# Down projection of the gated feed-forward cut into four column pieces instead of three, with its PSUM bank counts, waits and final output schedule adapted

A Trainium2 kernel in raw Bass, reviewed for correctness before it was run.

## The reference

~~~python
import math
import jax, jax.numpy as jnp
from jax import lax
import numpy as np
D_MODEL = 1024
BATCH = 1
SEQ = 1024
DEPTH = 1
DEC_BATCH = 8
DEC_SEQ = 4
PAST_LEN = 256
PAGE_SIZE = 128
MIX_WIDTH = D_MODEL
ATTN_WIDTH = MIX_WIDTH // 2
REC_WIDTH = MIX_WIDTH - ATTN_WIDTH
A_HEADS = 4
A_HD = ATTN_WIDTH // (2 * A_HEADS)
A_VD = 2 * A_HD
R_HEADS = 4
R_DK = REC_WIDTH // R_HEADS
R_DV = REC_WIDTH // R_HEADS
REC_CHUNK = 64
N_BUCKETS = 32
MAX_DISTANCE = 128
D_FF = ((8 * D_MODEL // 3 + 127) // 128) * 128
CONV_W = 3
Q_BLOCK = 128
EPS = 1e-6
IN_COLS = 3 * ATTN_WIDTH + 4 * REC_WIDTH
SPLITS = [ATTN_WIDTH, 2 * ATTN_WIDTH, 3 * ATTN_WIDTH,
          3 * ATTN_WIDTH + REC_WIDTH, 3 * ATTN_WIDTH + 2 * REC_WIDTH, 3 * ATTN_WIDTH + 3 * REC_WIDTH]
kernel_name = 'hymba_diffattn_hgrn2_convglu_step'
def rms_norm(x, g):
    xf = x.astype(jnp.float32)
    y = xf * lax.rsqrt(jnp.mean(xf * xf, axis=-1, keepdims=True) + EPS)
    return (y * g.astype(jnp.float32)).astype(x.dtype)
def rel_bucket(q_pos, k_pos):
    n = jnp.maximum(q_pos[:, None] - k_pos[None, :], 0)
    max_exact = N_BUCKETS // 2
    nf = jnp.maximum(n, 1).astype(jnp.float32)
    large = max_exact + (jnp.log(nf / max_exact) / math.log(MAX_DISTANCE / max_exact)
                         * (N_BUCKETS - max_exact)).astype(jnp.int32)
    large = jnp.minimum(large, N_BUCKETS - 1)
    return jnp.where(n < max_exact, n, large)
def diff_attn_block(q, k, v, q_pos, k_pos, rel_bias, lam):
    s = jnp.einsum('bqhmd,bkhmd->bhmqk', q, k).astype(jnp.float32) * (A_HD ** -0.5)
    bias = jnp.transpose(rel_bias.astype(jnp.float32)[rel_bucket(q_pos, k_pos)], (2, 0, 1))
    mask = k_pos[None, :] <= q_pos[:, None]
    s = jnp.where(mask, s + bias[None, :, None], -jnp.inf)
    p = jax.nn.softmax(s, axis=-1)
    a = p[:, :, 0] - lam * p[:, :, 1]
    return jnp.einsum('bhqk,bkhv->bqhv', a.astype(v.dtype), v)
def attn_prompt(q, k, v, rel_bias, lam):
    B, T = q.shape[0], q.shape[1]
    nqb = T // Q_BLOCK
    pos = jnp.arange(T, dtype=jnp.int32)
    qb = jnp.moveaxis(q.reshape(B, nqb, Q_BLOCK, A_HEADS, 2, A_HD), 1, 0)
    pb = pos.reshape(nqb, Q_BLOCK)
    ob = lax.map(lambda a: diff_attn_block(a[0], k, v, a[1], pos, rel_bias, lam), (qb, pb))
    return jnp.moveaxis(ob, 0, 1).reshape(B, T, A_HEADS, A_VD)
def hgrn_chunk(S, q, logf, kk, v):
    L = q.shape[2]
    b = jnp.cumsum(logf, axis=2)
    causal = jnp.tril(jnp.ones((L, L), dtype=bool))
    diff = b[:, :, :, None, :] - b[:, :, None, :, :]
    dec = jnp.exp(jnp.where(causal[None, None, :, :, None], diff, -jnp.inf))
    A = jnp.einsum('bhtk,bhsk,bhtsk->bhts', q, kk, dec)
    o = jnp.einsum('bhts,bhsv->bhtv', A, v) + jnp.einsum('bhtk,bhkv->bhtv', q * jnp.exp(b), S)
    b_last = b[:, :, -1:, :]
    S_new = jnp.exp(b_last[:, :, 0, :])[..., None] * S + jnp.einsum('bhsk,bhsv->bhkv', kk * jnp.exp(b_last - b), v)
    return S_new, o
def hgrn_mixer(rq, rf, ri, rg, S0, lb, g_norm, chunk):
    B, T = rq.shape[0], rq.shape[1]
    f = lb + (1.0 - lb) * jax.nn.sigmoid(rf.astype(jnp.float32))
    logf = jnp.log(f)
    kk = 1.0 - f
    heads = lambda t: t.astype(jnp.float32).reshape(B, T, R_HEADS, -1).transpose(0, 2, 1, 3)
    nC = T // chunk
    to_chunks = lambda t: jnp.moveaxis(t.reshape(B, R_HEADS, nC, chunk, t.shape[-1]), 2, 0)
    xs = (to_chunks(heads(rq)), to_chunks(heads(logf)), to_chunks(heads(kk)), to_chunks(heads(ri)))
    S_fin, o = lax.scan(lambda S, a: hgrn_chunk(S, *a), S0.astype(jnp.float32), xs)
    o = jnp.moveaxis(o, 0, 2).reshape(B, R_HEADS, T, R_DV).transpose(0, 2, 1, 3)
    o = rms_norm(o, g_norm) * jax.nn.silu(rg.astype(jnp.float32).reshape(B, T, R_HEADS, R_DV))
    return o.reshape(B, T, REC_WIDTH).astype(rq.dtype), S_fin.astype(S0.dtype)
def project(h, w, qk_g):
    B, T = h.shape[0], h.shape[1]
    z = h @ w
    aq, ak, av, rq, rf, ri, rg = jnp.split(z, SPLITS, axis=-1)
    aq = rms_norm(aq.reshape(B, T, A_HEADS, 2, A_HD), qk_g[0])
    ak = rms_norm(ak.reshape(B, T, A_HEADS, 2, A_HD), qk_g[1])
    av = av.reshape(B, T, A_HEADS, A_VD)
    return aq, ak, av, rq, rf, ri, rg
def mixer_out(o_attn, o_rec, subln, lam_init, w_out):
    B, T = o_attn.shape[0], o_attn.shape[1]
    oa = (rms_norm(o_attn, subln) * (1.0 - lam_init)).reshape(B, T, ATTN_WIDTH)
    return jnp.concatenate([oa, o_rec.astype(oa.dtype)], axis=-1) @ w_out
def conv_ffn(h, buf, w_gate, w_up, conv_w, conv_b, w_down):
    T = h.shape[1]
    a = h @ w_gate
    ext = jnp.concatenate([buf.astype(a.dtype), a], axis=1)
    c = conv_b + sum(conv_w[j] * ext[:, j:j + T] for j in range(CONV_W))
    y = (jax.nn.silu(c) * (h @ w_up)) @ w_down
    return y, ext[:, -(CONV_W - 1):]
def setup_inputs(seed: int = 0) -> dict:
    key = jax.random.key(seed)
    ks = jax.random.split(key, 24)
    n_pages = PAST_LEN // PAGE_SIZE
    used = DEC_BATCH * n_pages
    n_phys = used + max(1, used // 4)
    nrm = lambda k, s, sc: jax.random.normal(k, s, jnp.float32) * sc
    page_table = jax.random.permutation(ks[0], n_phys)[:used].reshape(DEC_BATCH, n_pages).astype(jnp.int32)
    return {
        'x_prompt': nrm(ks[1], (BATCH, SEQ, D_MODEL), 1.0),
        'x_sample': nrm(ks[2], (DEC_BATCH, DEC_SEQ, D_MODEL), 1.0),
        'cache_k': nrm(ks[3], (DEPTH, n_phys, PAGE_SIZE, A_HEADS, 2, A_HD), 1.0),
        'cache_v': nrm(ks[4], (DEPTH, n_phys, PAGE_SIZE, A_HEADS, A_VD), 1.0),
        'page_table': page_table,
        'state_hgrn': nrm(ks[5], (DEPTH, DEC_BATCH, R_HEADS, R_DK, R_DV), 0.3),
        'state_conv': nrm(ks[6], (DEPTH, DEC_BATCH, CONV_W - 1, D_FF), 1.0),
        'rel_bias': nrm(ks[7], (N_BUCKETS, A_HEADS), 0.5),
        'norm1_g': 1.0 + nrm(ks[8], (DEPTH, D_MODEL), 0.02),
        'w_in': nrm(ks[9], (DEPTH, D_MODEL, IN_COLS), D_MODEL ** -0.5),
        'qk_norm_g': 1.0 + nrm(ks[10], (DEPTH, 2, 2, A_HD), 0.02),
        'lambda_qk': nrm(ks[11], (DEPTH, 4, A_HD), 0.1),
        'subln_g': 1.0 + nrm(ks[12], (DEPTH, A_VD), 0.02),
        'hgrn_lb': nrm(ks[13], (DEPTH + 1, REC_WIDTH), 0.1),
        'hgrn_onorm_g': 1.0 + nrm(ks[14], (DEPTH, R_DV), 0.02),
        'w_out': nrm(ks[15], (DEPTH, MIX_WIDTH, D_MODEL), MIX_WIDTH ** -0.5),
        'norm2_g': 1.0 + nrm(ks[16], (DEPTH, D_MODEL), 0.02),
        'w_gate': nrm(ks[17], (DEPTH, D_MODEL, D_FF), D_MODEL ** -0.5),
        'w_up': nrm(ks[18], (DEPTH, D_MODEL, D_FF), D_MODEL ** -0.5),
        'conv_w': nrm(ks[19], (DEPTH, CONV_W, D_FF), CONV_W ** -0.5),
        'conv_b': nrm(ks[20], (DEPTH, D_FF), 0.01),
        'w_down': nrm(ks[21], (DEPTH, D_FF, D_MODEL), D_FF ** -0.5),
    }
def reference(x_prompt, x_sample, cache_k, cache_v, page_table, state_hgrn, state_conv, rel_bias,
              norm1_g, w_in, qk_norm_g, lambda_qk, subln_g, hgrn_lb, hgrn_onorm_g, w_out,
              norm2_g, w_gate, w_up, conv_w, conv_b, w_down):
    xp, xs = x_prompt, x_sample
    Bp, Tp = xp.shape[0], xp.shape[1]
    Bs, Ts = xs.shape[0], xs.shape[1]
    past_len = page_table.shape[1] * cache_k.shape[2]
    lb_all = jnp.cumsum(jax.nn.softmax(hgrn_lb.astype(jnp.float32), axis=0), axis=0)
    kp_l, vp_l, hp_l, cp_l, ks_l, vs_l, hs_l, cs_l = [], [], [], [], [], [], [], []
    for l in range(DEPTH):
        lam_init = 0.8 - 0.6 * math.exp(-0.3 * l)
        lp = lambda_qk[l].astype(jnp.float32)
        lam = jnp.exp(jnp.sum(lp[0] * lp[1])) - jnp.exp(jnp.sum(lp[2] * lp[3])) + lam_init
        lb = lb_all[l]
        h = rms_norm(xp, norm1_g[l])
        aq, ak, av, rq, rf, ri, rg = project(h, w_in[l], qk_norm_g[l])
        o_att = attn_prompt(aq, ak, av, rel_bias, lam)
        s0 = jnp.zeros((Bp, R_HEADS, R_DK, R_DV), xp.dtype)
        o_rec, S_p = hgrn_mixer(rq, rf, ri, rg, s0, lb, hgrn_onorm_g[l], REC_CHUNK)
        xp = xp + mixer_out(o_att, o_rec, subln_g[l], lam_init, w_out[l])
        buf0 = jnp.zeros((Bp, CONV_W - 1, D_FF), xp.dtype)
        y, cbuf_p = conv_ffn(rms_norm(xp, norm2_g[l]), buf0, w_gate[l], w_up[l], conv_w[l], conv_b[l], w_down[l])
        xp = xp + y
        kp_l.append(ak); vp_l.append(av); hp_l.append(S_p); cp_l.append(cbuf_p)
        h = rms_norm(xs, norm1_g[l])
        aq, ak, av, rq, rf, ri, rg = project(h, w_in[l], qk_norm_g[l])
        past_k = cache_k[l][page_table].reshape(Bs, past_len, A_HEADS, 2, A_HD)
        past_v = cache_v[l][page_table].reshape(Bs, past_len, A_HEADS, A_VD)
        k_all = jnp.concatenate([past_k.astype(ak.dtype), ak], axis=1)
        v_all = jnp.concatenate([past_v.astype(av.dtype), av], axis=1)
        q_pos = past_len + jnp.arange(Ts, dtype=jnp.int32)
        k_pos = jnp.arange(past_len + Ts, dtype=jnp.int32)
        o_att = diff_attn_block(aq, k_all, v_all, q_pos, k_pos, rel_bias, lam)
        o_rec, S_s = hgrn_mixer(rq, rf, ri, rg, state_hgrn[l], lb, hgrn_onorm_g[l], Ts)
        xs = xs + mixer_out(o_att, o_rec, subln_g[l], lam_init, w_out[l])
        y, cbuf_s = conv_ffn(rms_norm(xs, norm2_g[l]), state_conv[l], w_gate[l], w_up[l], conv_w[l], conv_b[l], w_down[l])
        xs = xs + y
        ks_l.append(ak); vs_l.append(av); hs_l.append(S_s); cs_l.append(cbuf_s)
    return (xp, xs, jnp.stack(kp_l), jnp.stack(vp_l), jnp.stack(hp_l), jnp.stack(cp_l),
            jnp.stack(ks_l), jnp.stack(vs_l), jnp.stack(hs_l), jnp.stack(cs_l))
_drawn_inputs = setup_inputs
def setup_inputs(seed=0):
    import zlib
    import numpy as np
    out = dict(_drawn_inputs(seed))
    spreads = {}
    factors = {'qk_norm_g': 2.815,
     'subln_g': 5.941,
     'hgrn_onorm_g': 7.491,
     'norm2_g': 2.835,
     'conv_b': 8.0}
    for name, (base, spread) in spreads.items():
        noise = np.random.default_rng([zlib.crc32(name.encode()), seed]).standard_normal(out[name].shape)
        drawn = base * np.exp(spread * noise) if base else spread * noise
        out[name] = __import__('jax').numpy.asarray(drawn.astype(out[name].dtype))
    for name, factor in factors.items():
        out[name] = (out[name] * factor).astype(out[name].dtype)
    return out
~~~

## The kernel before

This version passed the check below.

Parts that the change does not touch are left out, as marked.

~~~python
import math
from contextlib import ExitStack
import numpy as np
import concourse.bass as bass
from concourse import mybir
F32 = mybir.dt.float32
F32R = mybir.dt.float32r
I32 = mybir.dt.int32
ALU = mybir.AluOpType
ACT = mybir.ActivationFunctionType
AX = mybir.AxisListType
P = 128
D = 1024
KC = D // P
T = 1024
NB = 8
TS = 4
NS = NB * TS
TT = T + NS
NT = T // P
NPC = 3
PW = TT // NPC
H = 4
HD = 64
FW = H * P
PARTS = 7
FF = 2816
FC = FF // P
PAST = 256
EPS = 1e-6
MASKED = -1.0e30
LEVELS = 8
SLEVELS = 3
LAM_INIT = 0.8 - 0.6 * math.exp(0.0)
N_BUCKETS, MAX_DISTANCE = 32, 128
BW = 3 * P
NK = PAST + NS
VECTORS = {"norm1_g": (0, KC), "norm2_g": (8, KC), "conv_w": (16, 3 * FC), "conv_b": (82, FC), "qk_norm_g": (104, 2),
           "subln_g": (106, 1), "hgrn_onorm_g": (107, 1), "hgrn_lb": (108, 2 * H)}
NVEC = 116
TABLES = 7
# ... lines 42 to 73 left out
def open_memory(nc, ctx, sems):
    def sb(name, shape, dt=F32):
        return ctx.enter_context(nc.sbuf_tensor(name, shape, dt))
    def ps(name, shape):
        return ctx.enter_context(nc.psum_tensor(name, shape, F32))
    def sem(name):
        sems.append(nc.alloc_semaphore(name))
# ... lines 81 to 88 left out
def split_weights(nc, ones, raw, hi, lo, link):
    link(nc.gpsimd.tensor_tensor(hi, raw, ones.rearrange("p (o c) -> p o c", o=1).broadcast_to(list(raw.shape)), ALU.mult))
    return nc.gpsimd.tensor_tensor(lo, raw, hi.bitcast(F32), ALU.subtract)
def split_product(nc, out, whi, wlo, hi, lo):
    chunks = hi.shape[1]
    for k in range(chunks):
# ... lines 95 to 98 left out
Q_POS, K_POS, V_POS, F_POS, G_POS, RQ_POS, RI_POS = range(PARTS)
COLUMNS = [0, 1, 2, 4, 6, 3, 5]
NCK = PARTS * H
ROOM = 26080
OA_AT, OR_AT, ACC_AT, AH_AT, SMALL_AT = 15168, 16192, 17632, 12288, 14400
HH_AT = ROOM
HL_AT = HH_AT + KC * TT
W_AT = HL_AT + KC * TT
CP_AT = W_AT + 3 * D
TOTAL_AT = CP_AT + 2 * TT
PLACED = TOTAL_AT + TT
TA_ORDER = ["v0", "v2", "k1", "a0", "a1", "a2", "a3", "a4", "a5", "kd0", "a6", "a7", "kd2", "ri0", "ri2"]
TB_ORDER = ["v1", "k0", "k2", "p0", "p1", "p2", "p3", "b4", "p4", "b5", "p5", "kd1", "b6", "p6", "b7", "p7", "ri1"]
L_USE = {0: 0, 1: 2, 2: 3, 3: 7, 4: 8, 5: 9, 6: 11, 7: 12}
SG_USE, U_USE, SO_USE, SU_USE, SA_USE, O_USE, SR_USE = 4, 5, 10, 13, 15, 17, 19
REC_PER = (11, 11)
HP = P // 2
# ... lines 116 to 123 left out
FIRST = NPC * NPC
# ... lines 125 to 132 left out
X_AT = [0, 1024, 2048, 3168, 4192, 5472, 7584, 8608, 9632]
RB_AT, HF_AT, W2_AT, SKEW_AT, LQ_AT = 10656, 11712, 12768, 15840, 17376
VROWS_AT, LPROD_AT, RELROW_AT, DIST_AT = 5216, 5344, 6528, 7040
SQK_AT, LNK_AT, OLD_SQ_AT = 4192, 7584, 3168
X_GROUP = [0, 1, 2, 3, 3, 3, 4, 4, 4]
X_LANDED = [32, 16, 16, 48, 48]
BATCH = 3
# ... lines 140 to 146 left out
def trunk(nc, io, keep, room, at):
    with ExitStack() as ctx:
# ... lines 149 to 153 left out
        Q, K, ZV = part(0, TT), part(1056, TT), part(2112, TT)
        KTOK, V = tiles(3168, NT + 1), tiles(4320, NT + 1)
        S1, S2 = part(5472, TT), part(6528, TT)
        RQ, KK, B, QD = part(7584, TT), part(8640, TT), part(9696, TT), part(10752, TT)
        KDT, RI = tiles(11808, NT + 1), tiles(12960, NT + 1)
        RG = part(14112, TT)
        OA = part(15168, T)
        OR = part(16192, TT)
        ST = tiles(17248, NT + 1)
        SIN = tiles(18400, NB)
        E = part(19424, 2 * T).rearrange("p (m t) -> p m t", m=2)
        near = part(21472, 4 * P).rearrange("p (m t) -> p m t", m=2)
        A, At = [part(21984, T), part(24032, T)], [part(23008, T), part(25056, T)]
        X = [part(19424 + j * TT, TT) for j in range(4)]
        AT = tiles(24032, NT)
        KDM = tiles(25056, NB)[0:NS]
# ... lines 170 to 172 left out
        SQK, LNK = part(SQK_AT, TT), part(LNK_AT, TT)
# ... lines 174 to 197 left out
        KT = [at(f"s_KT{j}", [P, H, PAST], HH_AT + 4096 + 1024 * j) for j in range(4)]
        V_ROOM = [at(f"s_V{j}", [P, 2, FW], HH_AT + 8192 + 1024 * j) for j in range(4)] + kp
        QZ = at("s_QZ", [P, NB, H, 32], HH_AT + 12288)
        OV = at("s_OV", [P, 2, FW], HH_AT + 13312)
        PT = at("s_PT", [P, 2, 2, P], HH_AT + 14336)
        sc = at("s_sc", [P, 2, NK], HH_AT + 14848)
        VN = at("s_VN", [NS, FW], HH_AT + 15424)
        PTN = at("s_PTN", [NS, 2, P], HH_AT + 15936)
# ... lines 206 to 223 left out
        ATS = sb("ATS", [NS, NS])
        zp = [ps(f"z_ps{b}", [P, 512]) for b in range(2)]
        S = ps("S", [P, 2, T])
        TA = ps("TA", [P, 512])
        TB = ps("TB", [P, 512])
# ... lines 229 to 304 left out
        with nc.Block() as block:
# ... lines 306 to 478 left out
            def _(pe):
                mm = nc.tensor.matmul
                ident = keep["ident"]
                def unit(h, pos, n):
# ... lines 483 to 485 left out
                    pe.wait_ge(z_free, k - 1)
                    split_product(nc, zp[k % 2][:, 0:PW], whi[ck % 2], wlo[ck % 2], hh[:, :, piece(n)], hl[:, :, piece(n)]).then_inc(z_ready, 1)
                def sums(h, i, n):
                    j = sums_of(h, i, n)
# ... lines 490 to 652 left out
                def turn_weights(g):
# ... lines 654 to 657 left out
                    nc.tensor.transpose(trs[g][:, P:2 * P], sc[:, g, P:2 * P], ident[:, :])
                    nc.tensor.transpose(trs[g][0:NS, 2 * P:3 * P], sc[:, g, PAST:NK], ident[:, :]).then_inc(pt_ready, 1)
                def sample_values(g):
                    pe.wait_ge(pt_free, g + 1)
# ... lines 662 to 869 left out
                pe.wait_ge(vec_in, 16 * len(VECTORS))
                nc.tensor.transpose(pvec, vrows, ident[0:NVEC, 0:NVEC]).then_inc(tab_ready, 1)
                token_scales(0)
                first_units(0, UNITS_0)
# ... lines 874 to 881 left out
            def _(act):
                a = nc.scalar.activation
                link = keep["act_chain"].of(act)
                def high(ck):
# ... lines 886 to 889 left out
                    elif ck > 4:
                        act.wait_ge(z_ready, NPC * (ck - 1))
                    a(whi[s][:, :, :], raw[s][:, :, :], ACT.Copy).then_inc(whi_ready, 1)
                def bank_of(k):
                    return first_z[k % NPC] if k < FIRST else zp[k % 2]
# ... lines 895 to 1182 left out
            def _(dve):
# ... lines 1184 to 1189 left out
                def weight_low(ck):
                    s = slot_of(ck)
                    dve.wait_ge(whi_ready, ck + 1)
                    v.tensor_tensor(wlo[s][:, :, :], raw[s][:, :, :], whi[s][:, :, :].bitcast(F32), ALU.subtract).then_inc(w_ready, 1)
                def from_a(h, name, dst, first, end):
                    rows = P if first < NT else NS
# ... lines 1196 to 1325 left out
                def output_gate(h):
                    gain = vector(keep, "hgrn_onorm_g")
                    dve.wait_ge(rg_ready, h + 1)
                    for half in range(2):
                        u = O_USE + half
                        part = slice(512 * half, 512 * half + 512)
                        dve.wait_ge(sqo_ready, 3 * h + 2 + half)
                        v.scalar_tensor_tensor(OR[:, part], rec[u % 2], gain, RG[:, part], ALU.mult, ALU.mult).then_inc(rec_free[u % 2], 1)
# ... lines 1334 to 1406 left out
                def spread_queries():
                    dve.wait_ge(qz_clear, 1)
                    for i in range(H):
                        for m in range(2):
                            rows, col = slice(m * HD, (m + 1) * HD), 8 * i + 4 * m
                            last = v.tensor_copy(QZ[rows, :, i, col:col + TS], keep["QS"][rows, i, :].rearrange("p (b t) -> p b t", t=TS))
                    last.then_inc(qz_ready, 1)
# ... lines 1414 to 1502 left out
                def token_scales(b):
                    cols = slice(BATCH * P * b, min(BATCH * P * (b + 1), TT))
                    dve.wait_ge(ms_ready, b + 1)
                    v.tensor_copy(rb0[:, cols], xms[:, 0:cols.stop - cols.start]).then_inc(rb_ready, 1)
# ... lines 1507 to 1585 left out
                link(v.reciprocal(lbm[:, :], lbs[:, :]))
                link(v.tensor_tensor(keep["lb0"][:, :], lbe[:, 0, :], lbm[:, :], ALU.mult))
                link(v.tensor_scalar(keep["lb1"][:, :], keep["lb0"][:, :], -1.0, 1.0, ALU.mult, ALU.add))
                scale(0, 1, K)
                dve.wait_ge(x_stored, 16 * NPC)
                dve.wait_ge(keep["skewed"], 16 * (H + 1))
                link(v.memset(ST[:, 0, :], 0.0))
                for h in range(H - 1):
                    attention(h)
                    recurrence(h)
                attention(H - 1)
                last_recurrence(H - 1)
LAST_TILES = {(1, 1): 0, (1, 4): 1, (2, 1): 2, (2, 3): 3, (2, 5): 4}
LAST = []
for n in range(NPC):
    for d in range(KC):
        LAST.append(("unit", n, d))
        if (n, d) in LAST_TILES:
            LAST.append(("tile", LAST_TILES[n, d], 0))
LAST += [("tile", t, 0) for t in range(len(LAST_TILES), NT + 1)]
G2 = 2
GROUPS = FC // G2
DN_FIRST, DN_PER = 2, 2 + KC * NPC // 2
NORM_SLOTS = {3: (0, 1), 4: (2, 3), 5: (4, 5), 6: (6, 7)}
O_ORDER = [0, 1, 2, 4, 5, 6, 3, 7]
O_SPLITS = [(0, k) for k in O_ORDER] + [(1, 3), (2, 3), (1, 7), (2, 7), (1, 0), (1, 1), (1, 2), (1, 4), (1, 5), (1, 6),
                                        (2, 0), (2, 1), (2, 2), (2, 4), (2, 5), (2, 6)]
def tail(nc, io, keep, room, at):
    with ExitStack() as ctx:
        sb, ps, sem = open_memory(nc, ctx, keep["sems"])
        names = ("g0", "u0", "g1", "u1", "d0", "d1")
        whi = {n: keep["m_hi"][k] for k, n in enumerate(names)}
        wlo = {n: keep["m_lo"][k] for k, n in enumerate(names)}
        ahi = [at(f"f_ahi{c}", [P, TT], OA_AT + c * TT, F32R) for c in range(G2)]
        alo = [at(f"f_alo{c}", [P, TT], AH_AT + c * TT, F32R) for c in range(G2)]
        ohi = [whi[n][:, :, :] for n in names] + [t[:, 0:D].rearrange("p (k c) -> p k c", k=KC) for t in ahi]
        olo = [wlo[n][:, :, :] for n in names] + [t[:, 0:D].rearrange("p (k c) -> p k c", k=KC) for t in alo]
        hh = at("f_hi", [P, KC, TT], HH_AT, F32R)
        hl = at("f_lo", [P, KC, TT], HL_AT, F32R)
        OA, OR = room[:, OA_AT:OA_AT + T], room[:, OR_AT:OR_AT + TT]
        acc = room[:, ACC_AT:ACC_AT + KC * TT].rearrange("p (k t) -> p k t", k=KC)
        OS, total, raw, o_first = keep["OS"], keep["total"], keep["m_raw"], keep["o_first"]
        cp = at("f_cp", [P, 2, TT], CP_AT)
# ... lines 1629 to 1638 left out
        up = [ps(f"f_up{n}", [P, 512]) for n in range(NPC)]
        dn = [ps(f"f_dn{n}", [P, 512]) for n in range(2)]
        ms, oms = gp[2], dn[1]
        yp = [gp[0:2], up[0:2]]
        ybuf = [cp[:, p, 0:D] for p in range(2)] + [raw[:, p, :, :].rearrange("p k c -> p (k c)") for p in range(3)]
# ... lines 1644 to 1663 left out
        dn_ready = [sem(f"dn_ready{b}") for b in range(2)]
        dn_free = [sem(f"dn_free{b}") for b in range(2)]
        ah_ready, al_ready = sem("ah_ready"), sem("al_ready")
        conv_stored = sem("conv_stored")
        y_ready, y_free = keep["turned"], keep["evicted"]
# ... lines 1669 to 1675 left out
        cs_view = io["conv_sample"].rearrange("b j (c f) -> c (b j) f", f=P)
        new = slice(T, TT)
        def slot(k):
            return (KC + k) % 3
# ... lines 1680 to 1683 left out
        def rows(view, i):
            return view[bass.ds(i, 1)].rearrange("o r f -> r (o f)")
        def dn_use(g, first, k):
            return k + 1 if first else g * DN_PER + (DN_FIRST - DN_PER + k + 1)
        clear_last(nc, keep)
        with nc.Block() as block:
            @block.sync
            def _(sp):
                for s, n in ((dn_free[0], 1), (dn_free[1], 1), (g_free, NPC), (u_free, NPC), (g_ready, 2 * NPC),
                             (u_ready, 2 * NPC), (conv_stored, 32), (al_ready, 2), (c_ready, 1), (s_ready, 1), (gs_ready, 1), (g18_ready, 1)):
                    sp.sem_inc(s, n)
                def residual(n):
                    sp.dma_start(acc[:, :, piece(n)], io["x_d"][:, :, piece(n)]).then_inc(x_back[n], 16)
                def staged(n):
                    w = T - n * PW if n == NPC - 1 else PW
                    sp.dma_start(acc[:, 0:H - 1, n * PW:n * PW + w], io["o_d"][0:H - 1, :, n * PW:n * PW + w].rearrange("h p t -> p h t")).then_inc(o_in[n], 16)
                    sp.dma_start(acc[:, H:2 * H - 1, piece(n)], io["o_d"][H:2 * H - 1, :, piece(n)].rearrange("h p t -> p h t")).then_inc(o_in[n], 16)
                def output_weights(d):
                    sp.wait_ge(w_ready, d - 2)
# ... lines 1703 to 1715 left out
                sp.wait_ge(scr_clear, 1)
                with sp.Fori(0, GROUPS) as g:
                    for k, (n, view) in enumerate(zip(names, (g_view, u_view, g_view, u_view, d_view, d_view))):
                        c = g * G2 + (k // 2 if k < 4 else k - 4)
                        sp.wait_ge(w_ready, g * 6 + (KC + k - 2))
                        sp.dma_start(raw[:, slot(k), :, :], part(view, c)).then_inc(raw_in[slot(k)], 16)
# ... lines 1722 to 1733 left out
            def _(pool):
# ... lines 1735 to 1741 left out
                for k, n in enumerate(names):
                    pool.wait_ge(raw_in[slot(k)], landed(k))
                    pool.wait_ge(m_ready, 2 * KC + k + 1)
                    split_weights(nc, keep["ones"][:, :], raw[:, slot(k), :, :], whi[n][:, :, :], wlo[n][:, :, :], link).then_inc(w_ready, 1)
                with link.loop(GROUPS - 1, 6) as g1:
                    g = g1 + 1
                    for k, n in enumerate(names):
# ... lines 1749 to 1753 left out
                        elif n == "d0":
                            pool.wait_ge(g_ready, g * (2 * NPC) + (2 * NPC + NPC + 1))
                        split_weights(nc, keep["ones"][:, :], raw[:, slot(k), :, :], whi[n][:, :, :], wlo[n][:, :, :], link).then_inc(w_ready, 1)
            @block.tensor
            def _(pe):
                def product(n, d, chunks, first, last):
                    bank = up[(n * KC + d) % NPC][:, 0:PW]
                    for k in chunks:
                        if (n, d) == (0, 0):
                            pe.wait_ge(low_ready, O_SPLITS.index((0, k)) + 1)
                        nc.tensor.matmul(bank, ohi[d][:, k, :], hh[:, k, piece(n)], start=(first and k == chunks[0]), stop=False)
                        nc.tensor.matmul(bank, ohi[d][:, k, :], hl[:, k, piece(n)], start=False, stop=False)
                        ins = nc.tensor.matmul(bank, olo[d][:, k, :], hh[:, k, piece(n)], start=False, stop=(last and k == chunks[-1]))
                    return ins
                def mixed(n, d):
# ... lines 1769 to 1778 left out
                def mixed_first():
                    for d in range(NPC):
                        pe.wait_ge(w_ready, d + 1)
                        product(0, d, O_ORDER[:-1], True, False)
                    for d in range(NPC):
                        product(0, d, O_ORDER[-1:], False, True).then_inc(m_ready, 1)
                def squares(n):
                    pe.wait_ge(total_ready, KC * (n + 1))
                    if n:
                        pe.wait_ge(ln_ready, n)
                    nc.tensor.matmul(ms[:, 0:PW], keep["ones"][:, :], total[:, piece(n)], start=True, stop=True).then_inc(ms_ready, 1)
                for n in range(NPC):
                    nc.tensor.matmul(gp[n][:, 0:PW], keep["ones"][:, :], total[:, piece(n)], start=True, stop=True).then_inc(srm_ready, 1)
                pe.wait_ge(osq_ready, 1)
                nc.tensor.matmul(oms[:, 0:H * NS], keep["ones"][:, :], rs[:, 0, :, :].rearrange("p h t -> p (h t)"), start=True, stop=True).then_inc(oms_ready, 1)
                mixed_first()
                for n in range(NPC):
# ... lines 1796 to 1800 left out
                        mixed(n, d)
                def branch(g, first, c, b, which):
                    banks, ready, free = ((gp, g_ready, g_free), (up, u_ready, u_free))[b]
                    n = names[2 * c + b]
                    pe.wait_ge(w_ready, g * 6 + (2 * c + b + 1 + KC))
                    for i in which:
                        if first and c == 0 and b == 0:
                            pe.wait_ge(lo_ready, lo_before + KC * (i + 1))
                        pe.wait_ge(free, g * (2 * NPC) + (NPC * c + i + 1))
                        split_product(nc, banks[i][:, 0:PW], whi[n], wlo[n], hh[:, :, piece(i)], hl[:, :, piece(i)]).then_inc(ready, 1)
                def group(g, first):
                    def old_gates(c):
                        k = 0 if c == 0 else (1 if first else 1 + KC * NPC // 2)
                        pe.wait_ge(scr_in, g * 32 + 16 * (c + 1))
                        pe.wait_ge(dn_free[0], dn_use(g, first, k))
                        nc.tensor.transpose(dn[0][:, 0:P], scr[:, :], keep["ident"][:, :]).then_inc(dn_ready[0], 1)
                    def last_gates(c):
                        k = 0 if c == 0 else (1 if first else 1 + KC * NPC // 2)
                        pe.wait_ge(g18_ready, g * 2 + (c + 2))
                        pe.wait_ge(dn_free[1], dn_use(g, first, k))
                        nc.tensor.transpose(dn[1][0:2 + 2 * NB, 0:P], g18[:, :], keep["ident"][:, :]).then_inc(dn_ready[1], 1)
                    if first:
                        pe.wait_ge(orb_ready, 1)
                    old_gates(0)
                    if first:
                        pe.wait_ge(m_free, NPC * KC)
                        branch(g, first, 0, 0, (0,))
                        squares(NPC - 1)
                        branch(g, first, 0, 0, (1,))
                        branch(g, first, 0, 1, (0, 1))
# ... lines 1831 to 1833 left out
                        branch(g, first, 0, 0, range(NPC))
                        branch(g, first, 0, 1, range(NPC))
                    last_gates(0)
                    if not first:
                        down(g)
                    old_gates(1)
                    branch(g, first, 1, 0, range(NPC))
                    branch(g, first, 1, 1, range(NPC))
                    last_gates(1)
                def down_unit(g, first, j, d, n):
                    b = j % 2
                    pe.wait_ge(dn_free[b], dn_use(g, False, first + j // 2))
                    out = dn[b][:, 0:PW]
                    for c in range(G2):
                        w = f"d{c}"
                        nc.tensor.matmul(out, whi[w][:, d, :], ahi[c][:, piece(n)], start=(c == 0), stop=False)
                        nc.tensor.matmul(out, whi[w][:, d, :], alo[c][:, piece(n)], start=False, stop=False)
                        last = nc.tensor.matmul(out, wlo[w][:, d, :], ahi[c][:, piece(n)], start=False, stop=(c == G2 - 1))
                    last.then_inc(dn_ready[b], 1)
                def down(g):
                    pe.wait_ge(w_ready, g * 6 + KC)
                    pe.wait_ge(al_ready, g * (1 + NPC) + 2)
                    for j in range(KC * NPC):
                        down_unit(g, 1, j, *divmod(j, NPC))
                group(0, True)
                with pe.Fori(1, GROUPS) as g:
                    group(g, False)
                pe.wait_ge(w_ready, GROUPS * 6 + KC)
                for kind, i, d in LAST:
                    if kind == "unit":
                        if d == 0:
                            pe.wait_ge(al_ready, GROUPS * (1 + NPC) + 2 - (NPC - 1 - i))
                        down_unit(GROUPS, 0, i * KC + d, d, i)
                    else:
                        w = P if i < NT else NS
                        pieces = min(-(-(i + 1) * P // PW), NPC)
                        for b in range(2):
                            pe.wait_ge(dn_free[b], dn_use(GROUPS, False, pieces * KC // 2))
                        for b in range(2):
                            if i >= 2:
                                pe.wait_ge(y_free[b], turned_before + i - 1)
                            for j in range(4):
                                last = nc.tensor.transpose(yp[i % 2][b][0:w, j * P:(j + 1) * P], acc[:, 4 * b + j, i * P:i * P + w], keep["ident"][:, :])
                            last.then_inc(y_ready[b], 1)
            @block.scalar
            def _(act):
                a = nc.scalar.activation
                def high(d):
# ... lines 1882 to 1885 left out
                def square(n, d):
                    j = n * KC + d
                    act.wait_ge(m_free, j + 1)
                    if j >= 2:
                        act.wait_ge(total_ready, j - 1)
                    a(sq[j % 2], acc[:, d, piece(n)], ACT.Square).then_inc(rsq_ready, 1)
                def inverse(n):
                    act.wait_ge(ms_ready, n + 1)
# ... lines 1894 to 1900 left out
                def part_source(n, k):
                    w = T - n * PW if n == NPC - 1 and k < H else PW
                    cols = slice(n * PW, n * PW + w)
                    if k == H - 1:
                        return OA[:, cols], cols
                    if k == 2 * H - 1:
                        return OR[:, cols], cols
                    return (o_first[:, O_ORDER.index(k), :] if n == 0 else acc[:, k, cols]), cols
                def part_high(i):
                    n, k = O_SPLITS[i]
# ... lines 1911 to 1939 left out
                            act.wait_ge(on_ready, 1)
                            a(hh[:, 0:H, new], OS[:, :, :], ACT.Copy).then_inc(ohi_ready, 1)
                        if n and d == 2:
                            inverse(n - 1)
                        if n:
                            for k in NORM_SLOTS.get(d, ()):
                                split_high(n - 1, k)
                inverse(NPC - 1)
                for k in range(KC):
                    split_high(NPC - 1, k)
                def group(g, first):
                    def old_gates(c):
                        k = 0 if c == 0 else (1 if first else 1 + KC * NPC // 2)
                        act.wait_ge(c_ready, g * 2 + (c + 1))
                        act.wait_ge(g18_ready, g * 2 + (c + 1))
                        act.wait_ge(dn_ready[0], dn_use(g, first, k))
                        a(gsm[:, :, 0:2], dn[0][:, 0:2 * NB].rearrange("p (b j) -> p b j", j=2), ACT.Copy).then_inc(dn_free[0], 1)
                    def gates(c):
                        for i in range(NPC):
                            act.wait_ge(g_ready, g * (2 * NPC) + (2 * NPC + NPC * c + i + 1))
                            if first and c == 0 and i == 0:
                                act.wait_ge(lo_ready, lo_before + KC * NPC)
                            lo, hi = i * PW, min((i + 1) * PW, T)
                            if i == NPC - 1:
                                a(gsm[:, :, 2:2 + TS], gp[i][:, hi - lo:PW].rearrange("p (b t) -> p b t", t=TS), ACT.Copy).then_inc(gs_ready, 1)
                            a(gate[:, 2 + lo:2 + hi], gp[i][:, 0:hi - lo], ACT.Copy).then_inc(g_free, 1)
                    def last_gates(c):
                        k = 0 if c == 0 else (1 if first else 1 + KC * NPC // 2)
                        act.wait_ge(dn_ready[1], dn_use(g, first, k))
                        act.wait_ge(conv_stored, g * 64 + 32 * (c + 1))
                        a(cout[:, :], dn[1][0:2 + 2 * NB, 0:P], ACT.Copy).then_inc(dn_free[1], 1)
                        act.wait_ge(dn_free[1], dn_use(g, first, k) + 1)
                        i = g * G2 + c
                        act.dma_start(rows(cp_view, i), cout[0:2, :]).then_inc(conv_stored, 16)
                        act.dma_start(rows(cs_view, i), cout[2:2 + 2 * NB, :]).then_inc(conv_stored, 16)
                    def silu(c):
                        act.wait_ge(c_ready, g * 2 + (c + 2))
                        a(conv, conv, ACT.Silu).then_inc(s_ready, 1)
                    def high_part(c):
                        act.wait_ge(u_free, g * (2 * NPC) + (NPC * c + 2 * NPC))
                        if c == 0 and not first:
                            act.wait_ge(g_ready, g * (2 * NPC) + (2 * NPC + NPC + 1))
                        a(ahi[c][:, :], prod, ACT.Copy).then_inc(ah_ready, 1)
                    def high_piece(i):
                        act.wait_ge(u_free, g * (2 * NPC) + (2 * NPC + i + 1))
                        a(ahi[1][:, piece(i)], prod[:, piece(i)], ACT.Copy).then_inc(ah_ready, 1)
                    old_gates(0), gates(0), silu(0), last_gates(0)
                    if first:
# ... lines 1988 to 1991 left out
                group(0, True)
                with act.Fori(1, GROUPS) as g:
                    group(g, False)
                for t in range(NT + 1):
                    w = P if t < NT else NS
                    act.wait_ge(y_ready[1], turned_before + t + 1)
                    if t == 0:
                        act.wait_ge(al_ready, (1 + NPC) * GROUPS + 2)
                        act.wait_ge(w_ready, GROUPS * 6 + KC)
                    if t >= 5:
                        act.wait_ge(y_stored[t % 5], 16)
# ... lines 2003 to 2005 left out
            def _(dve):
                v = nc.vector
                link = keep["dve_chain"].of(dve)
                def add(n, d):
# ... lines 2010 to 2012 left out
                    dve.wait_ge(m_ready, j + 1)
                    v.tensor_tensor(acc[:, d, piece(n)], acc[:, d, piece(n)], up[j % NPC][:, 0:PW], ALU.add).then_inc(m_free, 1)
                def sum_up(n, d):
                    j = n * KC + d
# ... lines 2017 to 2022 left out
                def scale(n, k):
# ... lines 2024 to 2026 left out
                    if j >= NPC:
                        dve.wait_ge(lo_ready, lo_before + j - NPC + 1)
                    v.scalar_tensor_tensor(hf[:, j % NPC, :], acc[:, k, piece(n)], vector(keep, "norm2_g")[:, k:k + 1], total[:, piece(n)], ALU.mult, ALU.mult)\
                     .then_inc(hf_ready, 1)
                def split_low(n, k):
# ... lines 2032 to 2034 left out
                def part_low(i):
                    n, k = O_SPLITS[i]
                    w = T - n * PW if n == NPC - 1 and k < H else PW
                    cols = slice(n * PW, n * PW + w)
                    if k == H - 1:
                        src = OA[:, cols]
                    elif k == 2 * H - 1:
                        src = OR[:, cols]
                    else:
                        src = o_first[:, O_ORDER.index(k), :] if n == 0 else acc[:, k, cols]
                    dve.wait_ge(part_ready, i + 1)
                    v.tensor_tensor(hl[:, k, cols], src, hh[:, k, cols].bitcast(F32), ALU.subtract).then_inc(low_ready, 1)
# ... lines 2047 to 2074 left out
                    scale(NPC - 1, k)
                    if k:
                        split_low(NPC - 1, k - 1)
                split_low(NPC - 1, KC - 1)
                dve.wait_ge(lo_ready, lo_before + KC * NPC)
                link(v.memset(gate[:, 0:2], 0.0))
                def group(g, first, link):
                    def w(j, c):
                        return keep["vec"][:, bass.ds(g * G2 + (VECTORS["conv_w"][0] + j * FC + c), 1)]
                    def convolve(c):
                        bias = keep["vec"][:, bass.ds(g * G2 + (VECTORS["conv_b"][0] + c), 1)]
                        dve.wait_ge(g_free, g * (2 * NPC) + (NPC + NPC * c + NPC))
                        dve.wait_ge(dn_free[1], dn_use(g, first, 0 if c == 0 else (1 if first else 1 + KC * NPC // 2)))
                        v.tensor_copy(g18[:, 0:2], gate[:, T:T + 2])
                        v.tensor_copy(g18[:, 2:2 + 2 * NB].rearrange("p (b j) -> p b j", j=2), gsm[:, :, TS:TS + 2]).then_inc(g18_ready, 1)
                        old = conv[:, T:TT].rearrange("p (b t) -> p b t", t=TS)
                        if not (first and c == 0):
                            dve.wait_ge(ah_ready, g * (1 + NPC) + c)
                        v.tensor_scalar(conv[:, 0:T], gate[:, 2:T + 2], w(2, c), bias, ALU.mult, ALU.add)
                        link(v.tensor_scalar(old, gsm[:, :, 2:2 + TS], w(2, c), bias, ALU.mult, ALU.add))
                        v.scalar_tensor_tensor(conv[:, 0:T], gate[:, 1:T + 1], w(1, c), conv[:, 0:T], ALU.mult, ALU.add)
                        link(v.scalar_tensor_tensor(old, gsm[:, :, 1:1 + TS], w(1, c), old, ALU.mult, ALU.add))
                        v.scalar_tensor_tensor(conv[:, 0:T], gate[:, 0:T], w(0, c), conv[:, 0:T], ALU.mult, ALU.add)
                        v.scalar_tensor_tensor(old, gsm[:, :, 0:TS], w(0, c), old, ALU.mult, ALU.add).then_inc(c_ready, 1)
                    def multiply(c):
                        dve.wait_ge(s_ready, g * 2 + (c + 2))
                        dve.wait_ge(al_ready, g * (1 + NPC) + (c + 2))
                        for i in range(NPC):
                            dve.wait_ge(u_ready, g * (2 * NPC) + (2 * NPC + NPC * c + i + 1))
# ... lines 2104 to 2108 left out
                    def low(c):
                        dve.wait_ge(ah_ready, g * (1 + NPC) + (c + 1))
                        v.tensor_tensor(alo[c][:, :], prod, ahi[c][:, :].bitcast(F32), ALU.subtract).then_inc(al_ready, 1)
                    def low_piece(i):
                        dve.wait_ge(ah_ready, g * (1 + NPC) + (i + 2))
                        v.tensor_tensor(alo[1][:, piece(i)], prod[:, piece(i)], ahi[1][:, piece(i)].bitcast(F32), ALU.subtract).then_inc(al_ready, 1)
                    convolve(0), multiply(0)
                    if not first:
                        down(g)
                    low(0), convolve(1), multiply(1)
                def down_unit(g, first, j, d, n):
                    b = j % 2
                    dve.wait_ge(dn_ready[b], dn_use(g, False, first + j // 2))
                    v.tensor_tensor(acc[:, d, piece(n)], acc[:, d, piece(n)], dn[b][:, 0:PW], ALU.add).then_inc(dn_free[b], 1)
                def down(g):
                    for j in range(KC * NPC):
                        down_unit(g, 1, j, *divmod(j, NPC))
                group(0, True, link)
                with link.loop(GROUPS - 1, 4) as g1:
                    group(g1 + 1, False, link)
                for kind, i, d in LAST:
                    if kind == "unit":
                        down_unit(GROUPS, 0, i * KC + d, d, i)
                    else:
                        w = P if i < NT else NS
                        dve.wait_ge(y_ready[0], turned_before + i + 1)
                        if i == 0:
                            dve.wait_ge(w_ready, GROUPS * 6 + KC)
                        if i >= 5:
                            dve.wait_ge(y_stored[i % 5], 16)
# ... lines 2139 to 2179 left out
INPUTS = ["x_prompt", "x_sample", "cache_k", "cache_v", "page_table", "state_hgrn", "state_conv", "rel_bias",
          "norm1_g", "w_in", "qk_norm_g", "lambda_qk", "subln_g", "hgrn_lb", "hgrn_onorm_g", "w_out",
          "norm2_g", "w_gate", "w_up", "conv_w", "conv_b", "w_down"]
OUTPUTS = [("y_prompt", (1, T, D)), ("y_sample", (NB, TS, D)), ("k_prompt", (T, H, P)), ("v_prompt", (T, H, P)),
           ("hgrn_prompt", (H, P, P)), ("conv_prompt", (2, FF)), ("k_sample", (NS, H, P)), ("v_sample", (NS, H, P)),
           ("hgrn_sample", (NB, H, P, P)), ("conv_sample", (NB, 2, FF))]
SHAPES = [(1, T, D), (NB, TS, D), (1, 1, T, H, 2, HD), (1, 1, T, H, P), (1, 1, H, P, P), (1, 1, 2, FF),
          (1, NB, TS, H, 2, HD), (1, NB, TS, H, P), (1, NB, H, P, P), (1, NB, 2, FF)]
SCRATCH = [("skew", (H, P, BW)), ("x_d", (P, KC, TT)), ("o_d", (2 * H, P, TT))]
def program(nc, arrays):
    io = {}
    for name, a in arrays.items():
        io[name] = nc.dram_tensor(name, a.shape, mybir.dt.from_np(a.dtype), kind="ExternalInput").ap()
    for name, shape in OUTPUTS:
        io[name] = nc.dram_tensor(name, shape, F32, kind="ExternalOutput").ap()
    for name, shape in SCRATCH:
        io[name] = nc.dram_tensor(name, shape, F32, kind="Internal").ap()
    with ExitStack() as ctx:
# ... lines 2198 to 2205 left out
        for name in ("dve", "act", "pool"):
            keep[f"{name}_chain"] = Chain(ctx.enter_context(nc.semaphore(f"{name}_done")))
        keep["x_in"] = [ctx.enter_context(nc.semaphore(f"x_in{g}")) for g in range(len(X_LANDED))]
        for name in ("turned", "evicted"):
            keep[name] = [ctx.enter_context(nc.semaphore(f"{name}{b}")) for b in range(2)]
        for name in ("rb_ready", "hf_ready", "hi_ready", "lo_ready"):
            keep[name] = ctx.enter_context(nc.semaphore(name))
        keep["raw_in"] = [ctx.enter_context(nc.semaphore(f"raw_in_{s}")) for s in range(3)]
        keep["late_in"] = ctx.enter_context(nc.semaphore("late_in"))
        keep["skewed"] = ctx.enter_context(nc.semaphore("skewed"))
        keep["o_in"] = [ctx.enter_context(nc.semaphore(f"o_in_{n}")) for n in range(NPC)]
# ... lines 2217 to 2229 left out
def kernel(**inputs):
    import concourse.bacc as bacc
    from concourse.bass_utils import run_bass_kernel_spmd
    nc = bacc.Bacc("TRN2", target_bir_lowering=False, num_devices=1)
    arrays = {n: np.ascontiguousarray(inputs[n]) for n in INPUTS}
    arrays.update(constants())
# ... lines 2236 to 2239 left out
~~~

## The change

The down projection works over the 1056 token columns in four pieces of 264 (`DPC`, `DW`, `down_piece`) instead of the three pieces of 352 that the gate and up branches keep. The counts of uses of the two `dn` PSUM banks follow from `DPC`, so a steady group makes 18 uses of each bank instead of 14. In the last group the smaller pieces let the turned output tiles start earlier relative to the remaining products. Six of the nine tiles are now interleaved with the units instead of five.

~~~diff
--- before.py
+++ after.py
@@ -1594,19 +1594,23 @@
                     attention(h)
                     recurrence(h)
                 attention(H - 1)
                 last_recurrence(H - 1)
-LAST_TILES = {(1, 1): 0, (1, 4): 1, (2, 1): 2, (2, 3): 3, (2, 5): 4}
+DPC = 4
+DW = TT // DPC
+def down_piece(n):
+    return slice(n * DW, (n + 1) * DW)
+LAST_TILES = {(1, 1): 0, (1, 4): 1, (2, 1): 2, (2, 4): 3, (3, 1): 4, (3, 4): 5}
 LAST = []
-for n in range(NPC):
+for n in range(DPC):
     for d in range(KC):
         LAST.append(("unit", n, d))
         if (n, d) in LAST_TILES:
             LAST.append(("tile", LAST_TILES[n, d], 0))
 LAST += [("tile", t, 0) for t in range(len(LAST_TILES), NT + 1)]
 G2 = 2
 GROUPS = FC // G2
-DN_FIRST, DN_PER = 2, 2 + KC * NPC // 2
+DN_FIRST, DN_PER = 2, 2 + KC * DPC // 2
 NORM_SLOTS = {3: (0, 1), 4: (2, 3), 5: (4, 5), 6: (6, 7)}
 O_ORDER = [0, 1, 2, 4, 5, 6, 3, 7]
 O_SPLITS = [(0, k) for k in O_ORDER] + [(1, 3), (2, 3), (1, 7), (2, 7), (1, 0), (1, 1), (1, 2), (1, 4), (1, 5), (1, 6),
                                         (2, 0), (2, 1), (2, 2), (2, 4), (2, 5), (2, 6)]
@@ -1809,14 +1813,14 @@
                         pe.wait_ge(free, g * (2 * NPC) + (NPC * c + i + 1))
                         split_product(nc, banks[i][:, 0:PW], whi[n], wlo[n], hh[:, :, piece(i)], hl[:, :, piece(i)]).then_inc(ready, 1)
                 def group(g, first):
                     def old_gates(c):
-                        k = 0 if c == 0 else (1 if first else 1 + KC * NPC // 2)
+                        k = 0 if c == 0 else (1 if first else 1 + KC * DPC // 2)
                         pe.wait_ge(scr_in, g * 32 + 16 * (c + 1))
                         pe.wait_ge(dn_free[0], dn_use(g, first, k))
                         nc.tensor.transpose(dn[0][:, 0:P], scr[:, :], keep["ident"][:, :]).then_inc(dn_ready[0], 1)
                     def last_gates(c):
-                        k = 0 if c == 0 else (1 if first else 1 + KC * NPC // 2)
+                        k = 0 if c == 0 else (1 if first else 1 + KC * DPC // 2)
                         pe.wait_ge(g18_ready, g * 2 + (c + 2))
                         pe.wait_ge(dn_free[1], dn_use(g, first, k))
                         nc.tensor.transpose(dn[1][0:2 + 2 * NB, 0:P], g18[:, :], keep["ident"][:, :]).then_inc(dn_ready[1], 1)
                     if first:
@@ -1842,32 +1846,32 @@
                     last_gates(1)
                 def down_unit(g, first, j, d, n):
                     b = j % 2
                     pe.wait_ge(dn_free[b], dn_use(g, False, first + j // 2))
-                    out = dn[b][:, 0:PW]
+                    out = dn[b][:, 0:DW]
                     for c in range(G2):
                         w = f"d{c}"
-                        nc.tensor.matmul(out, whi[w][:, d, :], ahi[c][:, piece(n)], start=(c == 0), stop=False)
-                        nc.tensor.matmul(out, whi[w][:, d, :], alo[c][:, piece(n)], start=False, stop=False)
-                        last = nc.tensor.matmul(out, wlo[w][:, d, :], ahi[c][:, piece(n)], start=False, stop=(c == G2 - 1))
+                        nc.tensor.matmul(out, whi[w][:, d, :], ahi[c][:, down_piece(n)], start=(c == 0), stop=False)
+                        nc.tensor.matmul(out, whi[w][:, d, :], alo[c][:, down_piece(n)], start=False, stop=False)
+                        last = nc.tensor.matmul(out, wlo[w][:, d, :], ahi[c][:, down_piece(n)], start=False, stop=(c == G2 - 1))
                     last.then_inc(dn_ready[b], 1)
                 def down(g):
                     pe.wait_ge(w_ready, g * 6 + KC)
                     pe.wait_ge(al_ready, g * (1 + NPC) + 2)
-                    for j in range(KC * NPC):
-                        down_unit(g, 1, j, *divmod(j, NPC))
+                    for j in range(KC * DPC):
+                        down_unit(g, 1, j, *divmod(j, DPC))
                 group(0, True)
                 with pe.Fori(1, GROUPS) as g:
                     group(g, False)
                 pe.wait_ge(w_ready, GROUPS * 6 + KC)
                 for kind, i, d in LAST:
                     if kind == "unit":
                         if d == 0:
-                            pe.wait_ge(al_ready, GROUPS * (1 + NPC) + 2 - (NPC - 1 - i))
+                            pe.wait_ge(al_ready, GROUPS * (1 + NPC) + 2 - (NPC - -(-(i + 1) * DW // PW)))
                         down_unit(GROUPS, 0, i * KC + d, d, i)
                     else:
                         w = P if i < NT else NS
-                        pieces = min(-(-(i + 1) * P // PW), NPC)
+                        pieces = min(-(-(i + 1) * P // DW), DPC)
                         for b in range(2):
                             pe.wait_ge(dn_free[b], dn_use(GROUPS, False, pieces * KC // 2))
                         for b in range(2):
                             if i >= 2:
@@ -1948,9 +1952,9 @@
                 for k in range(KC):
                     split_high(NPC - 1, k)
                 def group(g, first):
                     def old_gates(c):
-                        k = 0 if c == 0 else (1 if first else 1 + KC * NPC // 2)
+                        k = 0 if c == 0 else (1 if first else 1 + KC * DPC // 2)
                         act.wait_ge(c_ready, g * 2 + (c + 1))
                         act.wait_ge(g18_ready, g * 2 + (c + 1))
                         act.wait_ge(dn_ready[0], dn_use(g, first, k))
                         a(gsm[:, :, 0:2], dn[0][:, 0:2 * NB].rearrange("p (b j) -> p b j", j=2), ACT.Copy).then_inc(dn_free[0], 1)
@@ -1963,9 +1967,9 @@
                             if i == NPC - 1:
                                 a(gsm[:, :, 2:2 + TS], gp[i][:, hi - lo:PW].rearrange("p (b t) -> p b t", t=TS), ACT.Copy).then_inc(gs_ready, 1)
                             a(gate[:, 2 + lo:2 + hi], gp[i][:, 0:hi - lo], ACT.Copy).then_inc(g_free, 1)
                     def last_gates(c):
-                        k = 0 if c == 0 else (1 if first else 1 + KC * NPC // 2)
+                        k = 0 if c == 0 else (1 if first else 1 + KC * DPC // 2)
                         act.wait_ge(dn_ready[1], dn_use(g, first, k))
                         act.wait_ge(conv_stored, g * 64 + 32 * (c + 1))
                         a(cout[:, :], dn[1][0:2 + 2 * NB, 0:P], ACT.Copy).then_inc(dn_free[1], 1)
                         act.wait_ge(dn_free[1], dn_use(g, first, k) + 1)
@@ -2083,9 +2087,9 @@
                         return keep["vec"][:, bass.ds(g * G2 + (VECTORS["conv_w"][0] + j * FC + c), 1)]
                     def convolve(c):
                         bias = keep["vec"][:, bass.ds(g * G2 + (VECTORS["conv_b"][0] + c), 1)]
                         dve.wait_ge(g_free, g * (2 * NPC) + (NPC + NPC * c + NPC))
-                        dve.wait_ge(dn_free[1], dn_use(g, first, 0 if c == 0 else (1 if first else 1 + KC * NPC // 2)))
+                        dve.wait_ge(dn_free[1], dn_use(g, first, 0 if c == 0 else (1 if first else 1 + KC * DPC // 2)))
                         v.tensor_copy(g18[:, 0:2], gate[:, T:T + 2])
                         v.tensor_copy(g18[:, 2:2 + 2 * NB].rearrange("p (b j) -> p b j", j=2), gsm[:, :, TS:TS + 2]).then_inc(g18_ready, 1)
                         old = conv[:, T:TT].rearrange("p (b t) -> p b t", t=TS)
                         if not (first and c == 0):
@@ -2118,12 +2122,12 @@
                     low(0), convolve(1), multiply(1)
                 def down_unit(g, first, j, d, n):
                     b = j % 2
                     dve.wait_ge(dn_ready[b], dn_use(g, False, first + j // 2))
-                    v.tensor_tensor(acc[:, d, piece(n)], acc[:, d, piece(n)], dn[b][:, 0:PW], ALU.add).then_inc(dn_free[b], 1)
+                    v.tensor_tensor(acc[:, d, down_piece(n)], acc[:, d, down_piece(n)], dn[b][:, 0:DW], ALU.add).then_inc(dn_free[b], 1)
                 def down(g):
-                    for j in range(KC * NPC):
-                        down_unit(g, 1, j, *divmod(j, NPC))
+                    for j in range(KC * DPC):
+                        down_unit(g, 1, j, *divmod(j, DPC))
                 group(0, True, link)
                 with link.loop(GROUPS - 1, 4) as g1:
                     group(g1 + 1, False, link)
                 for kind, i, d in LAST:
~~~

## The check

The check is the build for the chip, then a run in the instruction-level simulator with its race detector on. The run must end, and the outputs must be finite and agree with the reference within bounds. The ways it can end:

A. it passes
B. a data race: two accesses to the same memory (SBUF, PSUM or DRAM) that nothing orders, a PSUM bank conflict among them
C. a semaphore race: a wait that different increments can meet, or an increment or clear that is not ordered with a wait and can change what the wait sees
D. deadlock or hang: instructions wait on each other for ever, whether the build finds the cycle, the simulator stops, or the run times out
E. NaN or inf turns up in an output or on the way
F. wrong values: finite, but they differ from the reference by more than the check allows
G. a read of memory that was never written or still holds another tile's data, or an access out of bounds
H. the build refuses the kernel: no space, an operand or instruction that the hardware rules do not allow, or a check of the builder such as low-precision accumulation
I. the chip stops the program with an error

## The review, before the run

**Shape of the pieces.** `DW = TT // DPC` is 1056 / 4 = 264 exactly, so the four slices cover `acc`, `ahi` and `alo` with no gap or overlap. An output of 264 fp32 values fits one bank of 512. The starts are multiples of 1056 bytes, so they stay element-aligned.

**PSUM banks `dn[0]` and `dn[1]`.** The PE writes them; ACT frees the gate transposes and DVE frees the down units. Group 0 uses each bank twice, matching `DN_FIRST = 2`. A steady group uses `dn[0]` for `old_gates(0)` (k=0), 16 down units (k=1..16) and `old_gates(1)` (k=17 = `1 + KC * DPC // 2`). That is 18 uses, equal to `DN_PER`. `dn[1]` has the same count with `last_gates`. The five visible copies of the k expression (two on PE, two on ACT, one in `convolve`) all changed.

For group 1, `dn_use(1, False, 0)` is 18 + (2 − 18 + 1) = 3: one initial increment plus two frees. At the end `dn_free[b]` reaches 1 + 2 + 180 + 16 = 199. The last tiles wait for `dn_use(GROUPS, False, 16)` = 198 − 16 + 17 = 199, which is met exactly.

**`al_ready` in the last group.** It starts at 2 and gains 4 per group. The wait takes off `NPC - ceil((i+1)*264/352)`, and the ceilings for i = 0..3 are 1, 2, 3, 3. The waits are 44, 45, 46, 46. Value 44 means `low(0)` and `low_piece(0)`, which cover columns 0..351, and unit piece 0 needs 0..263. Value 45 covers 0..703, and piece 1 ends at 527. Value 46 covers everything. The unary minus binds before `*` and `//`, so the expression is a true ceiling.

**Tiles against `acc`.** With `pieces = min(-(-(i + 1) * P // DW), DPC)`, tiles 0 to 8 need 1, 1, 2, 2, 3, 3, 4, 4, 4 pieces. `LAST_TILES` puts tiles 0 and 1 in piece 1, tiles 2 and 3 in piece 2, tiles 4 and 5 in piece 3, and the rest after all units. Each needed unit is therefore issued before the PE waits for it. Straddling tiles are covered: tile 2 reads 256..383 and waits for pieces 0 and 1; tile 4 reads 512..639 and waits for pieces 0 to 2. Later DVE writes touch only later columns.

**Tile banks and buffers.** Tile 0 goes to `gp[0:2]` and tile 1 to `up[0:2]`, after `al_ready` 45 as before, so the last reads of `up[0]` and `up[1]` are behind. Tile 5 now sits between units and makes DVE wait for `y_stored[0]`. That store needs only tile 0's two evictions, which precede it, so no cycle forms. PE and DVE walk the same `LAST` list, and ACT takes tiles in the same order.

**`acc` between groups.** A unit's add frees its bank. `old_gates(1)` and `last_gates(1)` wait for all 17 earlier uses of their banks. The next group's `dn_ready` therefore orders the later read. Within a group the slices are disjoint. Once the slices straddle the old pieces, the first add still follows every earlier use of `acc`.

**`ahi`, `alo`, `g18`.** `down(g)` still precedes `branch(g, ..., 1, 0, ...)` on PE, and `high_part(0)` waits for that branch's first `g_ready`. `convolve(1)` waits for `dn_use(g, False, 17)`.

**Numerics and PSUM bits.** Every output element gets the same six products in the same order. Each unit opens with `start=(c == 0)`, and the bank is drained before reuse, which agrees with the Trainium skill's PSUM page on the first matmul of a group clearing the whole bank's bits. Columns 0..263 are written before they are read.

**Least trusted place.** The omitted sync code could hold a stale count of down units. Its loop runs from g = 0, where the steady `dn_use` formula does not fit, so such a use is unlikely. A clash of the new names `DW` or `DPC` with an omitted constant is the other remote risk.

Chances: A 93%, B 2%, C 1%, D 2%, E 0.3%, F 1%, G 0.3%, H 0.3%, I 0.1%.

Forecast: A

## The result

The version passed the check. It also gave the right result on a Trainium2 chip.

## Which parts matter

Each of these was run through the same check:

- the change without its part at lines 1846 to 1857 (from `out = dn[b][:, 0:PW]`) of the kernel before: was refused by the build ("IndexError: slice (Some(1056), Some(1408), None) for dimension 1 is out of range [0, 1056] for [128, 1056] /   line 2233, in program: tail(nc, io, keep, room, at) /   line 1761, in tail: @block.tensor")
- the change without its part at lines 1865 to 1869 (from `pe.wait_ge(al_ready, GROUPS * (1 + NPC) + 2 - (NPC - 1 - i))`) of the kernel before: deadlocked ("DeadlockException: Deadlock detected! / simulate(): machine quiescent with 12 timeline(s) still parked — deadlock: /   core 0 I-10630: parked on SemWait { wait: SyncWait { sync_type: semaphore, id: 242, ant_name: Some("dn_ready0"), wait_mode: sem_ge_imm, wait_value: Some(195), wait_reg: None }, receive_overhead_ns: 7 }")
- the change without its part at lines 2087 to 2125 (from `dve.wait_ge(dn_free[1], dn_use(g, first, 0 if c == 0 else (1 if first `) of the kernel before: was refused by the build ("IndexError: slice (Some(1056), Some(1408), None) for dimension 2 is out of range [0, 1056] for [128, 8, 1056] /   line 2233, in program: tail(nc, io, keep, room, at) /   line 2009, in tail: @block.vector")

## Why

The down projection now counts in fours while the gate and up branches still count in threes. The change holds because each count was moved exactly where it describes down units.

**Shape.** `DW = TT // DPC` is 264, so `down_piece(0)` to `down_piece(3)` cover columns 0 to 1055 exactly. PE and DVE must both use these slices. Leaving out the PE part at `down_unit` and `down`, or the DVE part that holds the same two and the gate wait of `convolve`, gave an IndexError on slice 1056 to 1408. That slice is `piece(3)`, which the new `LAST` list asks for with `n` = 3. These two slips cannot survive the build.

**Counts of the `dn` banks.** A steady group uses each bank for 16 units and two gate transposes, which is 18 and equals `DN_PER`. With `GROUPS` = 11, `dn_use(11, False, k)` is 183 + k. All nine tiles of `LAST` are gated by `pieces = min(-(-(i + 1) * P // DW), DPC)`. Tiles 6 to 8 wait for 199, which is 1 + 2 + 180 + 16, the final value of `dn_free`.

**`al_ready` for the last group.** The counter starts at 2 and gains `1 + NPC` = 4 in each of 11 groups, so it ends at 46. The new line waits for 44, 45, 46 and 46. The value 44 guarantees low parts for columns 0 to 351, 45 for 0 to 703 and 46 for all of them. Pieces 0 to 3 end at columns 263, 527, 791 and 1055, so each is covered.

**The run that decides.** With the old lines at 1865 to 1869 the expression for `i` = 3 asks for 44 + 2 + 1 = 47. In code order on DVE, every printed increment of `al_ready` lies in the groups, ahead of the `LAST` loop. On PE, the wait stands in front of the first unit of piece 3. DVE walks the same list, and its wait for that unit is `dn_ready[0]` at 183 + 12 = 195.

So PE waits for an increment that never comes, and DVE waits for the product behind PE's wait. The tool names exactly `dn_ready0` with value 195. PE's own parked wait is not in the quoted text and follows from the arithmetic.

The same reverted part held the old `pieces`. It would let tiles 6 to 8 wait for only 195. The units before them force 198, so the adds of the last two units would not be ordered before the transposes of tile 6. The deadlock came first, so this race is not run.

**`LAST_TILES`.** Tile 4 moved from `(2, 5)` to `(3, 1)`. At `(2, 5)` it would wait for `dn_free[0]` at 195. PE would have issued only 11 units on that bank by then, giving at most 194. The twelfth comes later in PE's own list, so this slip would hang (not run).

**Gate transposes.** `k = 0 if c == 0 else (1 if first else 1 + KC * DPC // 2)` gives 17 for `c` = 1 in a steady group. The copy in `old_gates` on PE left at 13 would not wait for the last unit's add, and the transpose could overwrite `dn[0]` under DVE's read (not run). In `last_gates` on PE the wait for `g18_ready` comes from `convolve(1)`, which follows those adds on DVE.

**Not settled.** No run isolates the five changed gate counts or `LAST_TILES`. The store behind `y_stored`, on which tile 5 now waits between units, is in left-out lines. The full pass covers it, but no printed line does.

## On a chip

The version also gave the right result on a Trainium2 chip, so the main gap is closed; nothing shown tells how many runs or which timings that covers. The skill page "PSUM — Partial Sum Buffer" says a group whose accumulation bits are cleared by another gives wrong numbers with no error. Here the code's `start=(c == 0)` and the `dn_free` waits before each reuse of a bank keep the groups apart.

## The review in hindsight

The forecast was right. The deciding step was the pair of sums on counters that end: `dn_free` reaching 199 against a last wait of 199, and `al_ready` "44, 45, 46, 46" against a final 46. The run without the new `al_ready` and `pieces` lines confirms that this was a live risk, since the old expression asks for 47. The review also checked that each interleaved tile's units are issued before PE waits for them, which rules out the hang that the old place of tile 4 would cause.

Two steps were weaker than they read. "Once the slices straddle the old pieces, the first add still follows every earlier use of `acc`" quotes no line. "That store needs only tile 0's two evictions" describes a store that is not printed. Both conclusions agree with the pass, but neither was closed by code on the page.

## What to carry to other kernels

When one of several loops that share a piece count gets its own count, go through every expression with the old name and decide which loop it counts. The slices left behind here ran past the end of the tensor and were refused by the build, which a smaller new count would not bring about. A wait left behind can ask for a value beyond the counter's final one and hang, as the run waiting on `dn_ready0` shows. Compute each semaphore's final value and compare it with the largest wait. Where two divisions of the same columns meet, convert with a ceiling and check the end column of each piece.
